# A change to a kernel

A Trainium2 kernel in raw Bass. Each change is traced through the code before it is run; then its result is given, and at the end why.

## The inputs

From the reference program:

~~~python
D_MODEL = 1024
BATCH = 1
SEQ = 256
DEPTH = 2
DEC_BATCH = 8
DEC_SEQ = 16
PAST_LEN = 128
CHUNK = 64
N_META = 16
MIX_WIDTH = D_MODEL
ATTN_WIDTH = MIX_WIDTH // 2
POOL_WIDTH = MIX_WIDTH - ATTN_WIDTH
HEAD_DIM = 64
N_HEADS = ATTN_WIDTH // (2 * HEAD_DIM)
POOL_WINDOWS = (2, 4, 8, 16)
N_POOL_GROUPS = len(POOL_WINDOWS)
POOL_GROUP_WIDTH = POOL_WIDTH // N_POOL_GROUPS
POOL_STATE = max(POOL_WINDOWS) - 1
IN_COLS = 3 * ATTN_WIDTH + POOL_WIDTH
N_EXPERTS = 16
N_EXPERT_GROUPS = 4
EXPERTS_PER_GROUP = N_EXPERTS // N_EXPERT_GROUPS
TOP_K = 2
D_EXPERT = D_MODEL // 2
Q_BLOCK = 128
ALPHA = (2 * DEPTH) ** 0.25
BETA = (8 * DEPTH) ** -0.25
LN_EPS = 1e-5
kernel_name = 'hybrid_stream_diffattn_pool_grouped_moe'
_drawn_inputs = setup_inputs
def setup_inputs(seed: int = 0) -> dict:
    key = jax.random.key(seed)
    ks = jax.random.split(key, 24)
    f32 = jnp.float32
    def nrm(k, shape, scale):
        return jax.random.normal(k, shape, f32) * scale
    v_col_scale = jnp.ones((IN_COLS,), f32).at[2 * ATTN_WIDTH:3 * ATTN_WIDTH].set(BETA)
    return {
        'x_prompt': nrm(ks[0], (BATCH, SEQ, D_MODEL), 1.0),
        'x_sample': nrm(ks[1], (DEC_BATCH, DEC_SEQ, D_MODEL), 1.0),
        'cache_k': nrm(ks[2], (DEPTH, DEC_BATCH, PAST_LEN, N_HEADS, 2 * HEAD_DIM), 1.0),
        'cache_v': nrm(ks[3], (DEPTH, DEC_BATCH, PAST_LEN, N_HEADS, 2 * HEAD_DIM), BETA),
        'state_pool': nrm(ks[4], (DEPTH, DEC_BATCH, POOL_STATE, POOL_WIDTH), 1.0),
        'meta_tokens': nrm(ks[5], (N_META, D_MODEL), 1.0),
        'ln_in_g': 1.0 + nrm(ks[6], (D_MODEL,), 0.05),
        'ln_in_b': nrm(ks[7], (D_MODEL,), 0.02),
        'w_in': nrm(ks[8], (DEPTH, D_MODEL, IN_COLS), D_MODEL ** -0.5) * v_col_scale,
        'lambda_qk': nrm(ks[9], (DEPTH, 4, HEAD_DIM), 0.1),
        'subln_w': 1.0 + nrm(ks[10], (DEPTH, 2 * HEAD_DIM), 0.05),
        'w_pool': nrm(ks[11], (DEPTH, N_POOL_GROUPS, POOL_GROUP_WIDTH, POOL_GROUP_WIDTH), POOL_GROUP_WIDTH ** -0.5),
        'pool_scale': 1.0 + nrm(ks[12], (DEPTH, POOL_WIDTH), 0.1),
        'w_out': nrm(ks[13], (DEPTH, MIX_WIDTH, D_MODEL), MIX_WIDTH ** -0.5 * BETA),
        'ln1_g': 1.0 + nrm(ks[14], (DEPTH, D_MODEL), 0.05),
        'ln1_b': nrm(ks[15], (DEPTH, D_MODEL), 0.02),
        'router_w': nrm(ks[16], (D_MODEL, N_EXPERTS), D_MODEL ** -0.5),
        'router_b': nrm(ks[17], (N_EXPERTS,), 0.01),
        'w_gate': nrm(ks[18], (DEPTH, N_EXPERTS, D_MODEL, D_EXPERT), D_MODEL ** -0.5),
        'w_up': nrm(ks[19], (DEPTH, N_EXPERTS, D_MODEL, D_EXPERT), D_MODEL ** -0.5),
        'w_down': nrm(ks[20], (DEPTH, N_EXPERTS, D_EXPERT, D_MODEL), D_EXPERT ** -0.5 * BETA),
        'ln2_g': 1.0 + nrm(ks[21], (DEPTH, D_MODEL), 0.05),
        'ln2_b': nrm(ks[22], (DEPTH, D_MODEL), 0.02),
    }
def setup_inputs(seed=0):
    import zlib
    import numpy as np
    out = dict(_drawn_inputs(seed))
    spreads = {}
    factors = {}
    for name, (base, spread) in spreads.items():
        noise = np.random.default_rng([zlib.crc32(name.encode()), seed]).standard_normal(out[name].shape)
        drawn = base * np.exp(spread * noise) if base else spread * noise
        out[name] = __import__('jax').numpy.asarray(drawn.astype(out[name].dtype))
    for name, factor in factors.items():
        out[name] = (out[name] * factor).astype(out[name].dtype)
    return out
~~~

## The kernel

This version passes the check below. Parts that the changes do not touch are left out, as marked.

~~~python
from contextlib import ExitStack
import numpy as np
import concourse.bass as bass
from concourse import mybir
F32 = mybir.dt.float32
F32R = mybir.dt.float32r
I32 = mybir.dt.int32
U32 = mybir.dt.uint32
ALU = mybir.AluOpType
ACT = mybir.ActivationFunctionType
X = mybir.AxisListType.X
DEPTH, D, NMETA, SEQ, DB, DS, PAST = 2, 1024, 16, 256, 8, 16, 128
P = 128
# ... lines 14 to 16 left out
NTOK = NMETA + SEQ + DB * DS
# ... lines 18 to 38 left out
C_ID, C_LN, C_HALF, C_EARLY = 0, 128, 128 + 16 * NORMS, 130 + 16 * NORMS
C_TRI = C_EARLY
# ... lines 41 to 89 left out
UNITS = [[(kind, h) for h in range(HEADS) for kind in ("frames0", "frames1", "decode")] for _ in range(DEPTH)]
# ... lines 91 to 122 left out
TASK = [{(kind, n): i for i, (kind, n, _) in enumerate(tasks)} for tasks in TASKS]
# ... lines 124 to 127 left out
def program(nc, t, o):
    ctx = ExitStack()
    with ctx:
# ... lines 131 to 139 left out
        PS = ctx.enter_context(nc.psum_tensor("PS", [P, 8, 512], F32))
# ... lines 141 to 144 left out
        CT = sb("CT", [P, C_END - 0])
# ... lines 146 to 156 left out
        ident, tri, ones = (CT[:, c:c + P] for c in (C_ID, C_TRI, C_ONE))
# ... lines 158 to 207 left out
        w_hi = [rounded(f"w_hi{i}", buf, at, SUB) for i, (buf, at) in
# ... lines 209 to 236 left out
        TURN_BANKS = [(4, 7), (2, 3), (5, 6), (1, 1)]
# ... lines 238 to 252 left out
        dve_step, pool_step, act_step = sem("dve_step"), sem("pool_step"), sem("act_step")
# ... lines 254 to 288 left out
        comb = sem("combined")
# ... lines 290 to 354 left out
        def rank_bank(l, n):
            return 4 if n + 1 == len(order(LN1[l])) else 5
# ... lines 357 to 359 left out
        DVE_TURNS = 4
# ... lines 361 to 368 left out
        def turn_rows(n, half, rows):
            at = turn_at(n, 4 * half)
            rows_wide = PS[:, TURN_BANKS[n][half], :].rearrange("p (k n) -> p k n", k=4)
            return rows_wide[:, :, at:at + rows]
# ... lines 373 to 377 left out
        def _(sp):
# ... lines 379 to 405 left out
                    load_up(l, 0, 0, E0, [projected] * 2)
                    sp.wait_ge(*projected)
                    load(4, expert_pairs(t["w_up"], l, 1))
                    sp.wait_ge(xg_in[1], 16 * (PAIRS * rb + 1))
                    load_down(l, 1, 2, E0 + 1, projected)
                    load_up(l, 2, 0, E0 + 2, [None] * 2)
                else:
                    load_up(l, 0, 0, E0, [None] * 2)
                    load_up(l, 1, 3, E0 + 1, [None] * 2)
                    load_down(l, 0, 5, E0, None)
                    load_up(l, 2, 0, E0 + 2, [None] * 2)
                    load_down(l, 1, 2, E0 + 1, None)
                load_up(l, 3, 3, E0 + 3, [None] * 2)
                load_down(l, 2, 5, E0 + 2, None)
                with sp.Fori(2, PAIRS) as i:
                    e = 2 * i
                    load_up(l, e, 0, E0 + e, [None] * 2)
                    load_down(l, e - 1, 2, E0 + e - 1, None)
                    load_up(l, e + 1, 3, E0 + e + 1, [None] * 2)
                    load_down(l, e, 5, E0 + e, None)
            def load_in(l, s, more, rb):
                if l > 0:
                    last = [(up_used, 128 * more + 116), (up_used, 128 * more + 120), (down_used, 64 * rb),
                            (up_used, 128 * more + 124)]
                    sp.wait_ge(*last[s])
                load(s, t["w_in"][l, :, s * 512:(s + 1) * 512].rearrange("(k p) n -> p k n", p=P))
            rb = 0
            sp.dma_start(H[:, 0, :], t["x_prompt"][0, 0:P, :]).then_inc(x_in[0], 16)
            sp.dma_start(H[:, 1, :], t["x_prompt"][0, P:2 * P, :]).then_inc(x_in[1], 16)
            sp.dma_start(H[0:NMETA, 3, :], t["meta_tokens"]).then_inc(x_in[3], 16)
            sp.dma_start(H[:, 2, :], t["x_sample"].rearrange("b t n -> (b t) n")).then_inc(x_in[2], 16)
            for l in range(DEPTH):
                if l > 0:
                    for j in range(4):
                        sp.wait_ge(y_in[j], 32 * l)
                for s in (1, 3, 2) if l > 0 else range(4):
                    load_in(l, s, more if l > 0 else 0, rb)
                    if l == 0 and s == 0:
                        for k, row in ((0, t["ln_in_g"]), (1, t["ln_in_b"])):
                            sp.dma_start(gb[:, k, :], row.partition_broadcast(P)).then_inc(gb_in, 16)
                        sp.dma_start(lq.rearrange("p l n -> p (l n)"),
                                     t["lambda_qk"].rearrange("l i d -> (l i d)").partition_broadcast(P)
                                     ).then_inc(lq_in, 16)
                        sp.dma_start(CT[:, C_EARLY:C_END], t["table"][:, C_EARLY:C_END]).then_inc(consts_in, 16)
                for half, s in enumerate(OUT_SLOT):
                    sp.wait_ge(proj_ps, 16 * l + 1 + max(POS[4 * s + c] for c in range(4)))
                    load(s, t["w_out"][l, :, 512 * half:512 * half + 512].rearrange("(k p) n -> p k n", p=P))
                    if l == 0:
                        if half == 0:
                            sp.wait_ge(zeros_set, 1)
                        sp.dma_start(ys[half][0:768, :].rearrange("(a p) n -> p a n", p=64),
                                     zeros.unsqueeze(1).broadcast_to([64, 12, D])).then_inc(ys_zero, 16)
                        sp.dma_start(ys[half][768:2 * NTOK, :], zeros[0:32]).then_inc(ys_zero, 16)
                round_(l, 16 * rb, True)
                sp.wait_ge(routed, l + 1)
                more = sp.value_load(more_rounds[0:1, 0:1], min_val=0, max_val=3)
                R = more + 1
                with sp.If(more > 0):
                    with sp.Fori(1, R) as r:
                        load_down(l, NE - 1, 2, 16 * (rb + r) - 1, None)
                        round_(l, 16 * (rb + r), False)
                rb = rb + R
                if l + 1 < DEPTH:
                    load_in(l + 1, 0, more, rb)
                load_down(l, NE - 1, 2, 16 * rb - 1, None)
                sp.wait_ge(xt_ps, 16 * rb)
                for k, row in ((0, t["ln2_g"][l]), (1, t["ln2_b"][l])):
                    sp.dma_start(gb_two[:, k, :], row.partition_broadcast(P)).then_inc(gb_in, 16)
            for j in tiles_of(DEPTH - 1):
                dst = o["y_prompt"][0, P * j:P * (j + 1), :] if j < 2 else o["y_sample"].rearrange("b t n -> (b t) n")
                if j < 2:
                    sp.wait_ge(h_done, ln_count(LN2[-1], j))
                    sp.dma_start(dst, H[:, j, :]).then_inc(y_out, 16)
                    continue
                for half in range(2):
                    sp.wait_ge(h_done, ln_count(LN2[-1], j) + half)
                    sp.dma_start(dst[:, 512 * half:512 * (half + 1)], H[:, j, 512 * half:512 * (half + 1)]
                                 ).then_inc(y_out, 16)
            sp.wait_ge(y_out, 64)
        @block.tensor
# ... lines 486 to 491 stand in the diff
                if n >= 2:
                    pe.wait_ge(hx_dve, n - 1)
                    pe.wait_ge(hx_act, n - 1)
                for ks in (range(DVE_TURNS), range(DVE_TURNS, KT)):
                    for k in ks:
                        bank, at = turned_at(0, n, k)
                        mm = pe.transpose(PS[:, bank, at:at + TN[j]], Z2[n % 2][0:TN[j], k * P:(k + 1) * P],
                                          ident[0:TN[j], 0:TN[j]])
                    mm.then_inc(hx_ps, 1)
            def turn_sum(l, n):
                q = LN1[l]
                j = order(q)[n]
                pe.wait_ge(res_done, 4 * l + n + 1)
                pe.wait_ge(hx_dve, TURNED[q] + n)
                pe.wait_ge(hx_act, TURNED[q] + n)
                for ks in (range(DVE_TURNS), range(DVE_TURNS, KT)):
                    for k in ks:
                        bank, at = turned_at(q, n, k)
                        mm = pe.transpose(PS[:, bank, at:at + TN[j]], H[0:TN[j], j, k * P:(k + 1) * P],
                                          ident[0:TN[j], 0:TN[j]])
                    mm.then_inc(hx_ps, 1)
            def turn_h(l, n):
                j = order(LN2[l])[n]
                pe.wait_ge(h_gained, n + 1)
                pe.wait_ge(diag_done, n + 1)
                if n == 2:
                    pe.wait_ge(comb, 3 * (l + 1))
                for k in range(KT):
                    at = turn_at(n, k)
                    mm = pe.matmul(PS[:, TURN_BANKS[n][k // 4], at:at + TN[j]], H[0:TN[j], j, k * P:(k + 1) * P],
                                   diag[n][0:TN[j], 0:TN[j]], start=True, stop=True)
                mm.then_inc(h_turned, 1)
            def logits(l, n):
                j, q = order(LN1[l])[n], LN1[l]
                pe.wait_ge(hx_dve, TURNED[q] + n + 1)
                pe.wait_ge(hx_act, TURNED[q] + n + 1)
                if n >= 1:
                    pe.wait_ge(ex_done, 4 * l + n)
                for k in range(KT):
                    mm = pe.matmul(PS[0:TN[j], 4, 0:NE], FT[:, k, TC[j]:TC[j] + TN[j]], rwg[:, k, :], start=(k == 0),
                                   stop=(k == KT - 1))
                mm.then_inc(lg_ps, 1)
            def rank(l, n):
                tiles = order(LN1[l])
                j = tiles[n]
                bank = rank_bank(l, n)
                pe.wait_ge(ex_done, 4 * l + n + 1)
                if n >= 1:
                    pe.wait_ge(rank_read, 4 * l + n)
                pe.wait_ge(mask_done, 4 * l + n)
                for m in range(n):
                    i = tiles[m]
                    pe.matmul(PS[0:TN[j], bank, 64:64 + NE], ones[0:TN[i], 0:TN[j]], mask[0:TN[i], i, :], start=(m == 0),
                              stop=False)
                pe.wait_ge(mask_done, 4 * l + n + 1)
                pe.matmul(PS[0:TN[j], bank, 64:64 + NE], tri[0:TN[j], 0:TN[j]], mask[0:TN[j], j, :], start=(n == 0),
                          stop=True).then_inc(rank_ps, 1)
            def index_part(l, n, bank, wide):
                tiles = order(LN1[l])
                j = tiles[n]
                if wide:
                    pe.wait_ge(shared, 4 * l + n + 1)
                c = slice(0, (3 if wide else 2) * NE)
                for k in range(2):
                    mm = pe.matmul(PS[:, bank, c], hot[k][0:TN[j], j, :], vals[0:TN[j], j, k, c],
                                   start=(n == 0 and k == 0), stop=(n == len(tiles) - 1 and k == 1),
                                   skip_group_check=True)
                return mm
            def last_share(l):
                last = len(order(LN1[l])) - 1
                for n in (last - 1, last):
                    j = order(LN1[l])[n]
                    pe.wait_ge(shared, 4 * l + n + 1)
                    for k in range(2):
                        mm = pe.matmul(PS[:, 5, 0:NE], hot[k][0:TN[j], j, :], vals[0:TN[j], j, k, 2 * NE:3 * NE],
                                       start=(n < last and k == 0), stop=(n == last and k == 1))
                mm.then_inc(share_ps, 1)
            def task_bank(l, i):
                if i >= 2:
                    e, n = emptied(l, i - 2)
                    pe.wait_ge(task_act if e == "act" else task_dve, n)
                return 4 + i % 2
            def term(n, a, b, c, start=False, stop=False):
                for k in range(KT):
                    mm = pe.matmul(PS[:, n % 2, c], a[:, k, :], b[:, k, c], start=(start and k == 0),
                                   stop=(stop and k == KT - 1))
# ... lines 578 to 584 stand in the diff
                    pe.wait_ge(wp_hi_done, 16 * l + 1)
                    term(0, wp(0), FThi, c, start=True)
                    turn_h(l - 1, 3)
                    pe.wait_ge(wp_lo_done, 16 * l + 1)
                    term(0, list(w_chunk(CHUNK_ORDER[0]))[1], FThi, c)
                    pe.wait_ge(ft_lo[l], 4)
                    term(0, wp(0), FTlo, c, stop=True).then_inc(proj_ps, 1)
                    pe.wait_ge(ft_lo[l], 5)
                    proj(l, CHUNK_ORDER[1])
                    return
                early, late, whole = slice(0, TC[2]), slice(TC[2], NTOK), slice(0, NTOK)
                hi = [wp(n) for n in range(2)]
                lo = [list(w_chunk(CHUNK_ORDER[n]))[1] for n in range(2)]
                pe.wait_ge(ft_hi, 4 * l + 3)
                pe.wait_ge(wp_hi_done, 16 * l + 1)
                term(0, hi[0], FThi, early, start=True)
                pe.wait_ge(wp_lo_done, 16 * l + 1)
                term(0, lo[0], FThi, early)
                pe.wait_ge(ft_lo[l], 3)
                term(0, hi[0], FTlo, early, stop=True)
                pe.wait_ge(wp_hi_done, 16 * l + 2)
                pe.wait_ge(ft_hi, 4 * l + 4)
                term(1, hi[1], FThi, whole, start=True)
                pe.wait_ge(wp_lo_done, 16 * l + 2)
                term(1, lo[1], FThi, whole)
                term(0, hi[0], FThi, late, start=True)
                term(0, lo[0], FThi, late)
                pe.wait_ge(ft_lo[l], 4)
                term(0, hi[0], FTlo, late, stop=True).then_inc(proj_ps, 1)
                term(1, hi[1], FTlo, whole, stop=True).then_inc(proj_ps, 1)
            def proj(l, m):
                n = POS[m]
                if n >= 2:
                    pe.wait_ge(proj_sb, 16 * l + n - 1)
                hi, lo, c = wp(n), list(w_chunk(m))[1], slice(first_column(l, m), WIDE if l > 0 else NTOK)
                pe.wait_ge(wp_hi_done, 16 * l + n + 1)
                term(n, hi, FThi, c, start=True)
                pe.wait_ge(wp_lo_done, 16 * l + n + 1)
                term(n, lo, FThi, c)
                pe.wait_ge(ft_lo[l], 5 if l > 0 else 4)
                term(n, hi, FTlo, c, stop=True).then_inc(proj_ps, 1)
            def state_turned(l):
                bank = task_bank(l, TASK[l]["state", 0])
                pe.wait_ge(state_in, 16 * (l + 1))
                for g in range(4):
                    mm = pe.transpose(PS[:, bank, g * 120:(g + 1) * 120], spin[0:120, g * P:(g + 1) * P],
                                      ident[0:120, 0:120])
                mm.then_inc(task_ps, 1)
            def rows_turned(l, kind, h):
                bank = task_bank(l, TASK[l][kind, h])
                c, src = {"v": (V_, vT), "u": (U_, D4[:, h, :])}[kind]
                pe.wait_ge(proj_sb, 16 * l + POS[chunk_of(c, h)] + 1)
                for y, x in enumerate((1, 2) if kind == "u" else range(4)):
                    mm = pe.transpose(PS[0:TN[x], bank, y * P:(y + 1) * P], src[:, TC[x]:TC[x] + TN[x]], ident)
                mm.then_inc(task_ps, 1)
            def pooled(l, g):
                bank = task_bank(l, TASK[l]["pm", g])
                if g == 0:
                    pe.wait_ge(wpool_in, 16 * (l + 1))
                pe.wait_ge(d4_done, 4 * l + g + 1)
                if g == 1:
                    pe.wait_ge(rw_gained, l + 1)
                    pe.matmul(PS[:, bank, NTOK:NTOK + 2 * NE], ones, rw_sum[:, :, :].rearrange("p k e -> p (k e)"),
                              start=True, stop=True)
                pe.matmul(PS[:, bank, 0:NTOK], wpool[:, g, :], D4[:, g, :], start=True, stop=True).then_inc(task_ps, 1)
            def scores(l, i):
                kind, h = UNITS[l][i]
                if i >= 1:
                    pe.wait_ge(score_max, BASE[l] + i)
                if kind == "frames0":
                    pe.wait_ge(proj_sb, 16 * l + POS[chunk_of(K_, h)] + 1)
                if kind == "decode":
                    pe.wait_ge(ck_in, 16 * (HEADS * l + h + 1))
                    pe.wait_ge(qz_done, HEADS * l + h + 1)
                    for odd in range(2):
                        for c in range(DB // 2):
                            for m in range(2):
                                r = slice(64 * m, 64 * m + 64)
                                pe.matmul(PS[32 * c:32 * c + 32, 2 + m, 0:P], qz[r, h, c, odd, :],
                                          ck[r, 2 * c + odd, :], start=(odd == 0), stop=(odd == 1),
                                          skip_group_check=True)
# ... lines 666 to 679 left out
            def w_blocks(l, i):
# ... lines 681 to 683 left out
                if kind == "frames1" or kind == "frames0":
                    nb = 2 if kind == "frames1" else 1
                    for k in range(nb):
                        pe.transpose(PS[:, bank, k * P:(k + 1) * P], Wt[:, NMETA + k * P:NMETA + (k + 1) * P], ident)
                    mm = pe.transpose(PS[0:NMETA, bank, nb * P:(nb + 1) * P], Wt[:, 0:NMETA], ident)
                elif kind == "decode":
                    for k in range(2):
                        mm = pe.transpose(PS[:, bank, k * P:(k + 1) * P], Wt[:, k * P:(k + 1) * P], ident)
                else:
                    for g in range(HEADS):
                        mm = pe.transpose(PS[0:NMETA, bank, g * NMETA:(g + 1) * NMETA],
                                          Wt[0:NMETA, g * NMETA:(g + 1) * NMETA], ident[0:NMETA, 0:NMETA])
                mm.then_inc(task_ps, 1)
            def av(l, i):
# ... lines 698 to 711 left out
                else:
                    pe.matmul(out, wt[:, 1, :], V[:, 2, hs], start=True, stop=False, skip_group_check=True)
                    pe.wait_ge(cv_in, 16 * (HEADS * l + h + 1))
                    for b in range(DB):
                        r = b // 2 * 32
                        mm = pe.matmul(PS[r:r + 32, bank, 0:P], WTz[:, 32 * b:32 * b + 32], cv[:, b, :], start=False,
                                       stop=(b % 2 == 1), skip_group_check=True)
# ... lines 719 to 728 left out
            def o_turned(l, i):
                bank = task_bank(l, TASK[l]["o", i])
                pe.wait_ge(o_scaled, BASE[l] + i + 1)
                if UNITS[l][i][0] == "meta":
                    for g in range(HEADS):
                        mm = pe.transpose(PS[:, bank, g * NMETA:(g + 1) * NMETA], Om[:, g, :],
                                          ident[0:NMETA, 0:NMETA])
                else:
                    mm = pe.transpose(PS[:, bank, 0:P], Osb[i % 2], ident)
# ... lines 738 to 777 left out
                    out_early(l, j)
                    if 3 <= j:
                        av(l, j - 3)
                    h = j // 3
                    if h < HEADS:
                        if j % 3 == 1:
                            rows_turned(l, "u", h)
                        elif j % 3 == 2:
                            rows_turned(l, "v", h)
                    if j in POOLED_AT:
                        pooled(l, POOLED_AT[j])
                    if j < n:
                        scores(l, j)
                    if 2 <= j < n + 2:
                        w_blocks(l, j - 2)
                    if 4 <= j:
                        o_turned(l, j - 4)
                pe.wait_ge(xo_lo, xo_count(l, "frames0"))
                out_part(l, 0, (3,), last=True)
                if l == 0:
                    meta_av(l, 12)
            def out_proj(l):
                tiles = order(LN1[l])
                out_part(l, 1, (0, 1), halves=(1,), first=True)
                out_part(l, 1, (4, 5))
                pe.wait_ge(o_scaled, BASE[l] + 12)
                o_turned(l, 11)
                turn_sum(l, 0)
                out_part(l, 1, (6,))
                logits(l, 0)
                out_part(l, 1, (7,))
                if l == 0:
                    o_turned(l, 12)
                pe.wait_ge(xo_lo, xo_count(l, "frames1"))
                out_part(l, 1, (2, 3), last=True)
                for n in range(2, len(tiles)):
                    pe.wait_ge(res_done, 4 * l + n - 1)
                    pe.wait_ge(xo_lo, xo_count(l, "decode" if n == 2 else "meta"))
                    out_part(l, n, (4, 5, 6), first=True)
                    turn_sum(l, n - 1)
                    rank(l, n - 2)
                    out_part(l, n, (7,))
                    logits(l, n - 1)
                    out_part(l, n, (0, 1))
                    out_part(l, n, (2, 3), last=True)
            def first_x(l, n):
                tiles = order(LN1[l])
                j = tiles[n]
                pe.wait_ge(h_done, ln_count(LN1[l], n))
                pe.wait_ge(seat0_done, 4 * l + n + 1)
                for k in range(KT):
                    mm = pe.matmul(PS[:, 2 + k // 4, k % 4 * P:(k % 4 + 1) * P], H[0:TN[j], j, k * P:(k + 1) * P],
                                   seat0[0:TN[j], j, :], start=(n == 0 and k % 4 == 0), stop=(n + 1 == len(tiles)),
                                   skip_group_check=True)
                    if n + 1 == len(tiles) and k == KT // 2 - 1:
                        mm.then_inc(xt_half_ps, 1)
                return mm
            def keys_turned(l, heads):
                pe.wait_ge(res_done, 4 * l + len(order(LN1[l])) - 1)
                for h in heads:
                    if h >= 1:
                        pe.wait_ge(k_kept, HEADS * l + h)
                    bank = key_bank(l)
                    for x in range(4):
                        mm = pe.transpose(PS[0:TN[x], bank, x * P:(x + 1) * P], kT[:, h, TC[x]:TC[x] + TN[x]], ident)
                    mm.then_inc(k_turned, 1)
            def route(l):
                last = len(order(LN1[l])) - 1
                pe.wait_ge(hx_dve, TURNED[LN1[l]] + last)
                pe.wait_ge(hx_act, TURNED[LN1[l]] + last)
                rank(l, last - 1)
                first_x(l, 0)
                turn_sum(l, last)
                keys_turned(l, (0,))
                logits(l, last)
                for n in range(1, last - 1):
                    first_x(l, n)
                pe.wait_ge(hot_done, 4 * l + last - 1)
                for n in range(last - 1):
                    index_part(l, n, key_bank(l) + 1, True)
# ... lines 858 to 863 stand in the diff
                pe.wait_ge(hot_done, 4 * l + last + 1)
                index_part(l, last - 1, key_bank(l) + 1, False)
                index_part(l, last, key_bank(l) + 1, False).then_inc(idx_ps, 1)
            def moe_round(l, rb, r, seated):
                def turn_x(i, par):
                    E = 16 * (rb + r) + 2 * i + par
                    gathered = PAIRS * (rb + r) + i + 1
                    pe.wait_ge(xg_in[par], 16 * (gathered - l - 1 if par == 0 else gathered))
                    if not (isinstance(i, int) and i == 0 and par == 0):
                        pe.wait_ge(xt_lo, E)
                    for k in range(KT):
                        mm = pe.transpose(PS[:, 2 + k // 4, k % 4 * P:(k % 4 + 1) * P],
                                          xg[par][:, k * P:(k + 1) * P], ident)
                    mm.then_inc(xt_ps, 1)
                def up_half(i, par, n, js, by_halves=False):
                    E = 16 * (rb + r) + 2 * i + par
                    for j in js:
                        lo = quarter(3 * par + n, j)[1]
                        if by_halves and j == 0:
                            pe.wait_ge(xt_half_hi, l + 1)
                        if by_halves and j == 2:
                            pe.wait_ge(xt_hi, E + 1)
                        pe.wait_ge(up_hi, 8 * E + 4 * n + j + 1)
                        for x in (x_hi[par], x_lo[par]):
                            if by_halves and j == 0 and x is x_lo[par]:
                                pe.wait_ge(xt_half_lo, l + 1)
                            elif n == 0 and j == (2 if by_halves else 0) and x is x_lo[par]:
                                pe.wait_ge(xt_lo, E + 1)
                            for k in range(2):
                                c = (2 * j + k) * P
                                pe.matmul(PS[:, n, :], x[:, c:c + P], w_hi[j][:, k * 512:(k + 1) * 512],
                                          start=(j == 0 and k == 0 and x is x_hi[par]), stop=False)
                        pe.wait_ge(up_lo, 8 * E + 4 * n + j + 1)
                        for k in range(2):
                            c = (2 * j + k) * P
                            mm = pe.matmul(PS[:, n, :], x_hi[par][:, c:c + P], lo[:, k * 512:(k + 1) * 512],
                                           start=False, stop=(j == 3 and k == 1))
                        mm.then_inc(up_used, 1)
                def up(i, par, first):
                    E = 16 * (rb + r) + 2 * i + par
                    pe.wait_ge(xt_hi, E + 1)
                    if not first:
                        pe.wait_ge(hid_done, E)
                    up_half(i, par, 0, range(4))
                    up_half(i, par, 1, range(4))
                def turn_hid(i, par, first):
                    E = 16 * (rb + r) + 2 * i + par
                    pe.wait_ge(hid_done, E + 1)
                    if not first:
                        pe.wait_ge(ht_lo, E)
                    for k in range(4):
                        mm = pe.transpose(PS[:, 4, k * P:(k + 1) * P], hid[:, k * P:(k + 1) * P], ident)
                    mm.then_inc(ht_ps, 1)
                def down(i, par, first, js=range(4), hidden=(h_hi, h_lo), bank=5):
                    E = 16 * (rb + r) + 2 * i + par
                    pe.wait_ge(ht_hi, E + 1)
                    pe.wait_ge(ht_lo, E + 1)
                    if bank == 0:
                        pe.wait_ge(hid_done, E + 1)
                    elif not first:
                        pe.wait_ge(o_sb, E)
                    if bank == 0 and seated:
                        js = range(2)
                    for j in js:
                        lo = quarter(5 if par == 0 else 2, j)[1]
                        c = slice(j * P, (j + 1) * P)
                        pe.wait_ge(down_hi, 4 * E + j + 1)
                        for h in hidden:
                            for half in range(2):
                                pe.matmul(PS[:, bank + half, :], h[:, c], w_hi[j][:, half * 512:(half + 1) * 512],
                                          start=(j == 0 and h is hidden[0]), stop=False)
                        pe.wait_ge(down_lo, 4 * E + j + 1)
                        for half in range(2):
                            mm = pe.matmul(PS[:, bank + half, :], hidden[0][:, c], lo[:, half * 512:(half + 1) * 512],
                                           start=False, stop=(j == 3))
                        mm.then_inc(down_used, 1)
                    if bank == 0 and seated:
                        down_end(E, bank)
                def down_end(E, bank):
                    for half in range(2):
# ... lines 944 to 955 left out
                def seats_turned():
                    pe.wait_ge(seat_end_done, l + 1)
                    for e in range(2):
                        for j in tiles_of(l):
                            mm = pe.transpose(PS[:, 2 + e, j * P:j * P + TN[j]], seat_end[e][0:TN[j], j, :],
                                              ident[0:TN[j], 0:TN[j]])
                    mm.then_inc(spread_ps, 1)
                def end_sum(n, e):
                    j = order(LN2[l])[n]
                    for half in range(2):
                        for x in (ob_hi[e], ob_lo[e]):
                            if e == 1 and n == 0:
                                pe.wait_ge(*((end_hi, 3 * l + 2 + half) if x is ob_hi[1] else (end_lo, 2 * l + 1 + half)))
                            mm = pe.matmul(PS[0:TN[j], SUM_BANKS[n] + half, :], spread[:, e, j * P:j * P + TN[j]],
                                           x[:, half * 512:(half + 1) * 512], start=(e == 0 and x is ob_hi[0]),
                                           stop=(e == 1 and x is ob_lo[1]))
                    if e == 1:
                        mm.then_inc(sum_ps, 1)
                def end_sums():
                    pe.wait_ge(spread_sb, l + 1)
                    pe.wait_ge(end_hi, 3 * l + 1)
                    pe.wait_ge(o_sb, 16 * rb + 15)
                    end_sum(0, 0)
                    end_sum(0, 1)
                    end_sum(1, 0)
                    end_sum(1, 1)
                    pe.wait_ge(o_sb, 16 * rb + 16)
                    for n in range(2, len(order(LN2[l]))):
                        if n == 3:
                            pe.wait_ge(first_kept, 1)
                        end_sum(n, 0)
                        end_sum(n, 1)
                def first_ups():
                    E = 16 * (rb + r)
                    if not seated:
                        pe.wait_ge(xt_hi, E + 1)
                    up_half(0, 0, 0, range(4), by_halves=seated)
                    up_half(0, 0, 1, range(2))
                    turn_x(0, 1)
                    up_half(0, 0, 1, range(2, 4))
                    pe.wait_ge(xt_hi, E + 2)
                    pe.wait_ge(silu_done, E + 1)
                    up_half(0, 1, 0, range(2))
                    turn_hid(0, 0, True)
                    if seated:
                        last_share(l)
                    up_half(0, 1, 0, range(2, 4))
                    up_half(0, 1, 1, range(4))
                def pair(i, first, last):
                    if first:
                        first_ups()
                    else:
                        up(i, 0, False)
                        turn_x(i, 1)
                        down(i - 1, 1, False)
                        turn_hid(i, 0, False)
                        up(i, 1, False)
                    if last and seated:
                        seats_turned()
                    if not last:
                        turn_x(i + 1, 0)
                    if last:
                        down(i, 0, False, range(2))
                        turn_hid(i, 1, False)
                        down(i, 0, False, range(2, 4))
                    else:
                        down(i, 0, first)
                        turn_hid(i, 1, False)
                if not seated:
                    turn_x(0, 0)
                pair(0, True, False)
                with pe.Fori(1, PAIRS - 1) as i:
                    pair(i, False, False)
                pair(PAIRS - 1, False, True)
                down(PAIRS - 1, 1, False, hidden=(h_hi_end, h_lo_end), bank=0)
                if seated:
                    end_sums()
                    pe.wait_ge(routed, l + 1)
                    return pe.value_load(more_rounds[0:1, 0:1], min_val=0, max_val=3)
            def other_rounds(l, rb, R):
                pe.wait_ge(sum_kept[l], len(tiles_of(l)))
                with pe.Fori(1, R) as r:
                    pe.wait_ge(idx_in, rb + r - l)
                    for n in range(len(order(LN1[l]))):
                        mm = index_part(l, n, 7, True)
                    mm.then_inc(idx_ps, 1)
# ... lines 1042 to 1048 stand in the diff
                route(l)
                more = moe_round(l, rb, 0, True)
                if l + 1 == DEPTH:
                    with pe.If(more > 0):
                        other_rounds(l, rb, more + 1)
                    return
                with pe.If(more < 1):
                    turn_h(l, 0)
                    turn_h(l, 1)
                    layer(l + 1, rb + 1)
                with pe.Else():
                    R = more + 1
                    other_rounds(l, rb, R)
                    turn_h(l, 0)
                    turn_h(l, 1)
                    layer(l + 1, rb + R)
            layer(0, 0)
        @block.vector
        def _(dve):
            steps = [0]
            def did(ins):
                steps[0] += 1
                ins.then_inc(dve_step, 1)
                return steps[0]
            def after(n):
                dve.wait_ge(dve_step, n)
            def then(ins):
                after(did(ins))
            def ln_front(q, j):
                n = TN[j]
                st = stats[0:n, j, :]
                for half in range(2):
                    c = did(dve.bn_stats(st[:, 6 * half:6 * half + 6], H[0:n, j, half * 512:(half + 1) * 512]))
                after(c)
                then(dve.bn_aggr(st[:, 12:14], st[:, 0:12]))
                dve.tensor_scalar(st[:, 14:15], st[:, 13:14], EPS, None, ALU.add).then_inc(ln_var, 1)
            def ln_z(n):
                j = order(0)[n]
                rows = TN[j]
                st = stats[0:rows, j, :]
                dve.wait_ge(ln_rstd, n + 1)
                if n >= 2:
                    dve.wait_ge(hx_ps, 2 * n - 2)
                dve.tensor_scalar(Z2[n % 2][0:rows], H[0:rows, j, :], st[:, 12:13], st[:, 15:16], ALU.subtract,
                                  ALU.mult).then_inc(z_done, 1)
            def ln_h_gain(q, n, out):
                j = order(q)[n]
                if n == 0:
                    dve.wait_ge(gb_in, 32 * (q + 1))
                return did(dve.scalar_tensor_tensor(out, H[0:TN[j], j, :], stats[0:TN[j], j, 12:13],
                                                    gb[0:TN[j], 0, :], ALU.subtract, ALU.mult))
            def ln_h_shift(q, n, src, gained_at):
                j = order(q)[n]
                after(gained_at)
                dve.scalar_tensor_tensor(H[0:TN[j], j, :], src, stats[0:TN[j], j, 15:16], gb[0:TN[j], 1, :], ALU.mult,
                                         ALU.add).then_inc(h_done, 1)
            def turned_h(n):
                j = order(0)[n]
                dve.wait_ge(hx_ps, 2 * n + 1)
                if n == 0:
                    dve.wait_ge(early_in, 16)
                for k in range(DVE_TURNS):
                    c = C_LN + k
                    bank, at = turned_at(0, n, k)
                    last = dve.tensor_scalar(FT[:, k, TC[j]:TC[j] + TN[j]], PS[:, bank, at:at + TN[j]],
                                             CT[:, c:c + 1], CT[:, c + KT:c + KT + 1], ALU.mult, ALU.add)
                last.then_inc(hx_dve, 1)
            def turned_sum(q, n):
                j = order(q)[n]
                dve.wait_ge(hx_ps, 2 * (TURNED[q] + n) + 1)
                bank, _ = turned_at(q, n, 0)
                dve.tensor_copy(FT[:, 0:DVE_TURNS, TC[j]:TC[j] + TN[j]],
                                PS[:, bank, :].rearrange("p (k n) -> p k n", k=DVE_TURNS)[:, :, 0:TN[j]]
                                ).then_inc(hx_dve, 1)
            def router_gained(l):
                q = LN1[l]
                for out, c in ((rwg, C_LN + 16 * q), (rwb, C_LN + 16 * q + KT)):
                    last = did(dve.tensor_tensor(out[:, :, :], rw, CT[:, c:c + KT].unsqueeze(2).broadcast_to([P, KT, NE]),
                                                 ALU.mult))
                after(last)
# ... lines 1129 to 1289 left out
            def seat(l, n):
                j = order(LN1[l])[n]
                p = slice(0, TN[j])
                rank = PS[p, rank_bank(l, n), 64:64 + NE]
# ... lines 1294 to 1486 left out
            def mean_taken(l, n):
# ... lines 1488 to 1491 left out
                dve.sem_inc(first_kept if n == 0 else comb, 1)
# ... lines 1493 to 1529 left out
            def turned_rest(l, n):
# ... lines 1531 to 1533 left out
                for half, bank in enumerate(TURN_BANKS[n]):
# ... lines 1535 to 1618 left out
            for l in range(DEPTH):
# ... lines 1620 to 1642 left out
                tiles = order(q)
                for n, j in enumerate(tiles):
# ... lines 1645 to 1648 left out
                    last = n + 1 == len(tiles)
# ... lines 1650 to 1662 left out
                    if n + 1 < len(tiles):
# ... lines 1664 to 1682 left out
                seat(l, len(tiles) - 1)
# ... lines 1684 to 1694 left out
        def _(act):
# ... lines 1696 to 1710 left out
            def turned_sum(q, n):
                j = order(q)[n]
                act.wait_ge(hx_ps, 2 * (TURNED[q] + n) + 2)
                bank, _ = turned_at(q, n, DVE_TURNS)
# ... lines 1715 to 1717 left out
            def turned_h(n):
                j = order(0)[n]
                act.wait_ge(hx_ps, 2 * n + 2)
                for k in range(DVE_TURNS, KT):
                    c = C_LN + k
                    bank, at = turned_at(0, n, k)
                    last = act.activation(FT[:, k, TC[j]:TC[j] + TN[j]], PS[:, bank, at:at + TN[j]],
# ... lines 1725 to 1752 left out
            def diagonal(l, n):
# ... lines 1754 to 1756 left out
                act.activation(diag[n][p, 0:TN[j]], ident[p, 0:TN[j]], ACT.Copy, scale=stats[p, j, 15:16]
# ... lines 1758 to 1762 left out
            def turned_hi(l, n):
# ... lines 1764 to 1766 left out
                for half, bank in enumerate(TURN_BANKS[n]):
# ... lines 1768 to 1771 left out
            def proj(l, m):
# ... lines 1773 to 1777 left out
                at = slice(first_column(l, m), NTOK)
                if l > 0:
                    act.activation(shift_cols[:, n:n + 1], PS[:, n % 2, NTOK:NTOK + 1], ACT.Copy).then_inc(shift_in, 1)
                    act.wait_ge(shift_in, n + 1)
                    act.activation(dst[:, at], PS[:, n % 2, at], ACT.Identity,
                                   bias=shift_cols[:, n:n + 1]).then_inc(proj_sb, 1)
                else:
                    act.activation(dst[:, at], PS[:, n % 2, at], ACT.Copy).then_inc(proj_sb, 1)
# ... lines 1786 to 1789 left out
            def state_kept(l):
                bank, _ = task(l, "state", 0)
# ... lines 1792 to 1834 left out
            def pooled(l, g):
                bank, _ = task(l, "pm", g)
# ... lines 1837 to 1855 left out
            def squared(l, i):
                if UNITS[l][i][0] == "meta":
                    bank, _ = task(l, "meta_av", i)
# ... lines 1859 to 1868 left out
            def mixed(l, i):
                kind, h = UNITS[l][i]
                bank, _ = task(l, "o", i)
# ... lines 1872 to 1878 left out
            def wo_split(l, rb, half, quarter):
                s = OUT_SLOT[half]
                w, hi, _ = wo(half, quarter)
# ... lines 1882 to 1888 left out
            def xo_split(l, what, task):
                x, hi, _ = xo(what)
# ... lines 1891 to 2161 left out
        def _(pool):
# ... lines 2163 to 2305 left out
            for l in range(DEPTH):
# ... lines 2307 to 2333 left out
                tiles = order(LN1[l])
                for n in range(len(tiles)):
# ... lines 2336 to 2341 left out
                    if n >= 1:
                        if n + 1 < len(tiles):
                            share(l, n - 1)
                        rows_out(l, n - 1)
                rows_out(l, len(tiles) - 1)
                share(l, len(tiles) - 2)
# ... lines 2348 to 2397 left out
def kernel(**inputs):
# ... lines 2399 to 2412 left out
    return tuple(r.results[0][f"out_{name}"] for name, _ in _OUTS)
~~~

## The check

Each version is built for the chip and then run in the instruction-level simulator with its race detector on. The run must end, and the outputs must be finite and agree with the reference within bounds. A version can fail by a data race, a semaphore race, a deadlock, NaN or inf, wrong values, a read of memory that it has not written, or a refusal by the build. The simulator fills memory that was never written with NaN and refuses most reads of bytes that still belong to an earlier tile.

## Change 1, to the kernel above

~~~diff
--- before.py
+++ after.py
@@ -486,6 +486,9 @@
         def _(pe):
             def chunk(s, use):
                 pe.wait_ge(landed[s], 16 * (use + 1))
+            def keep_busy(count, bank, at):
+                for _ in range(count):
+                    pe.matmul(PS[:, bank, at:at + P], ident, ident, start=True, stop=True, skip_group_check=True)
             def turn_z(n):
                 j = order(0)[n]
                 pe.wait_ge(z_done, n + 1)
@@ -578,7 +581,10 @@
                 return mm
             def first_two(l):
                 if l > 0:
+                    pe.wait_ge(comb, 3 * l)
+                    keep_busy(4, TURN_BANKS[2][0], 0)
                     turn_h(l - 1, 2)
+                    keep_busy(4, 0, 0)
                     pe.wait_ge(ft_hi, 4 * l + 3)
                     pe.wait_ge(bias_hi, 1)
                     c = slice(first_column(l, CHUNK_ORDER[0]), WIDE)
@@ -858,6 +864,7 @@
                 keys_turned(l, (1,))
                 first_x(l, last - 1)
                 keys_turned(l, (2,))
+                keep_busy(5, rank_bank(l, last), 2 * P)
                 rank(l, last)
                 keys_turned(l, (3,))
                 first_x(l, last).then_inc(xt_ps, 1)
@@ -1042,7 +1049,9 @@
                     moe_round(l, rb, r, False)
             pe.wait_ge(early_in, 16)
             for n in range(4):
+                keep_busy((9, 3, 8, 6)[n], 7, 0)
                 turn_z(n)
+            keep_busy(3, 7, 0)
             def layer(l, rb):
                 attention(l, rb)
                 out_proj(l)
~~~

### Trace

1. Hunks in order.
- H1 adds `keep_busy(count, bank, at)`: TensorE matmuls `ident` × `ident` into `PS[:, bank, at:at + P]`, `start=True`, no semaphore increment.
- H2, `first_two` for l = 1: `pe.wait_ge(comb, 3)`, four matmuls into bank `TURN_BANKS[2][0]` = 5, columns 0:128, before `turn_h(0, 2)`; four into bank 0, columns 0:128, after it.
- H3, `route`: five matmuls into `rank_bank(l, last)` = 4, columns 256:384, before `rank(l, last)`.
- H4, prologue: 9, 3, 8, 6 matmuls into bank 7, columns 0:128, before `turn_z(0..3)`, three more after.

2. H1 legality. Both operands are fp32 SBUF slices `CT[:, 0:128]`; the output is 128 fp32 columns inside one bank. `ident` lies below `C_EARLY`, and `pe.wait_ge(early_in, 16)` precedes the first call. No count changes, since nothing increments.

3. H4. Do the prologue transposes or their readers use bank 7? `turn_z` writes `turned_at(0, n, k)`, whose definition is left out. `keep_busy` for n = 1 runs directly after `turn_z(0)` with no wait on `hx_dve` or `hx_act`, while `turned_h(0)` reads after `hx_ps` ≥ 1 and 2. If tile 0's banks included 7, this would be a race. `turn_z` waits for n − 1 before trip n ≥ 2, so two bank sets alternate; which four banks is not printed. No printed line puts a prologue reader on bank 7.

4. H2, bank 5. `turn_h(l, n)` has `if n == 2: pe.wait_ge(comb, 3 * (l + 1))`; for `turn_h(0, 2)` that is 3, the same value as the new `3 * l` with l = 1. The guard that frees banks 5 and 6 is therefore repeated ahead of the dummy writes. `turn_h` has two more waits that the dummies do not get: `h_gained` ≥ 3 and `diag_done` ≥ 3. They gate the operands `H` and `diag[2]`. The earlier `down` results in banks 5, 6 are closed by `pe.wait_ge(o_sb, 16 * rb + 16)` in `end_sums`. `SUM_BANKS` is left out; `comb` is raised by `mean_taken` for n ≥ 1, three tiles, reaching 3.

5. Data in bank 5: `turn_h(0, 2)` follows with `start=True` on every block, and the Trainium skill (PSUM — Partial Sum Buffer) states that matmuls complete in program order, so the real values land last. Readers take only `at:at + rows` through `turn_rows`.

6. H2, bank 0. Last TensorE writes: the final `down(..., bank=0)` and possibly `end_sum`. The final down result is read before `pe.wait_ge(o_sb, 16 * rb + 16)`: with rb = 0, E = 15, count 16. A sum held in bank 0 is covered by `comb` ≥ 3 for n ≥ 1 and, on the same vector queue, `first_kept` for n = 0. `turn_h(0, 0..2)` use banks 4, 7, 2, 3, 5, 6, never 0. The skipped waits `ft_hi` and `bias_hi` gate the operand `FThi`. `term(0, wp(0), FThi, c, start=True)` then clears the bank's bits and overwrites `c`, and ScalarE `proj` reads only from `first_column`. Closed by the `comb` wait.

7. H3, bank 4. Users in `route`: `logits(l, last)` writes `PS[0:TN[j], 4, 0:NE]`; its reader raises `ex_done`. `rank(l, last)` begins with `pe.wait_ge(ex_done, 4 * l + n + 1)`, for l = 0, last = 3, value 4. The dummy matmuls are issued before this wait. Is any earlier wait a substitute? Between `logits(l, last)` and the new call for l = 0: `first_x(1)` waits `h_done` and `seat0_done` ≥ 2; `hot_done` ≥ `4 * l + last - 1` = 2; `index_part` waits `shared` ≥ 1, 2; `keys_turned(l, (1,))` waits `res_done` ≥ 3 and `k_kept` ≥ 1; `first_x(2)` waits `h_done` and `seat0_done` ≥ 3; `keys_turned(l, (2,))` waits `res_done` ≥ 3 and `k_kept` ≥ 2. All name tiles 0 to 2 or keys; none names the last tile's logits.

8. Could they imply it transitively? Only if one of these semaphores, such as `seat0_done` = 3 or `k_kept` = 2, is raised after the logits read, on the reader's queue or on another engine behind a wait that covers the read. Those lines are left out. In `out_proj` TensorE issues `logits(l, n - 1)` just after `rank(l, n - 2)`, so either queue order is possible.

9. What kind of conflict? The dummy columns 256:384 are disjoint from 0:16, so no byte is shared. The Trainium skill (PSUM — Partial Sum Buffer) states that a different address in the same bank and quadrant still collides. The dummies write all 128 partitions. The existence of `rank_bank` points the same way: non-last ranks go to bank 5, and only the last rank, guarded by `ex_done`, uses bank 4. `logits` also waits `ex_done` for the previous tile. The new writes bypass this guard.

10. Bits in bank 4: the `logits` group has stopped before the dummies; `rank` opens with `start=(m == 0)`. The index group accumulates in `key_bank(l) + 1`, left out; were it 4, the existing `logits` and `rank` starts would already break it. `first_x` accumulates in banks 2, 3. Values stay intact.

11. Weighing. No deadlock or value fault appears. The printed lines show a TensorE write to bank 4 moved ahead of the only wait covering the read of the last logits. An unprinted transitive order through `k_kept` or `seat0_done` could close it, and bank 7 in the prologue is a second open place. The forecast is a PSUM bank race.

Verdict before the run: it fails with a data race (chance of passing: 45 in 100).

### Result

The version failed with a data race.

~~~text
PsumBankConflict: PSUM bank conflict (core 0): PE WRITE(PS) and the earlier DVE READ(PS) both use PSUM bank 4, partitions 0-31, and nothing orders them: the earlier instruction is DVE instruction #338 and engine PE is only synchronized with DVE instructions through #334.
Prior Instruction I-10672 : DVE TensorScalarPtr wait:S[dve_step]>=192 out=[dt.float32@lgt_set:[[16, 16], [1, 16]]] in=[dt.float32@PS_set+2048:[[4096, 16], [1, 16]], dt.float32@stats_set+63:[[64, 16], [1, 1]], dt.float32@offset_set:[[16, 16], [1, 16]]] op0=AluOpType.mult reverse0=False op1=AluOpType.subtract reverse1=False apply_transpose=False is_tensor_scalar_addr=False is_scalar_tensor_tensor=True is_tensor_tensor_scan=False negate_second_output=False  update:S[dve_step]++1
Current Instruction I-1991 :  PE Matmult out=[dt.float32@PS_set+2304:[[4096, 128], [1, 128]]] in=[dt.float32@CT_set:[[1616, 128], [1, 128]], dt.float32@CT_set:[[1616, 128], [1, 128]]] start_tensor_calc=True stop_tensor_calc=True tile_size=(128, 128) tile_position=(0, 0) 
~~~

## Trying a fix

Step 7 found it. `PS_set+2304` is bank 4, column 256, the dummy output; `PS_set+2048` is the 16-row logits read, DVE #338. PE's waits reach only #334. The dummies must follow `rank`'s `ex_done` wait, yet still precede its final mask wait.

~~~diff
--- before.py
+++ after.py
@@ -543,4 +543,6 @@
                     pe.wait_ge(rank_read, 4 * l + n)
                 pe.wait_ge(mask_done, 4 * l + n)
+                if n + 1 == len(tiles):
+                    keep_busy(5, bank, 2 * P)
                 for m in range(n):
                     i = tiles[m]
@@ -865,5 +867,4 @@
                 first_x(l, last - 1)
                 keys_turned(l, (2,))
-                keep_busy(5, rank_bank(l, last), 2 * P)
                 rank(l, last)
                 keys_turned(l, (3,))
~~~

The five matmuls now follow `ex_done` ≥ 4 for l = 0, so the logits read is finished, and `rank` still overwrites its own columns afterwards. No semaphore count changes, and both layers are covered. The remaining risk is the code not yet reached: the dummies in banks 5 and 0 of `first_two`, whose only new guard is `comb`. `SUM_BANKS` is unprinted, so a second conflict there is possible but less likely than a pass. Chance of passing: 84 in 100.

The patched version passed the check.

The patch cures the reported conflict and keeps all five matmuls; the patched version was not run on a chip. "must follow `rank`'s `ex_done` wait" and "so the logits read is finished" go further than the run: `rank_read` and the first `mask_done` wait also precede the dummies, and the increments are unprinted. What it gives up is filler during these three waits; the passage before the final `mask_done` wait remains.

## Why change 1 failed

The deciding rule comes from the Trainium skill (PSUM — Partial Sum Buffer): two engines that access one bank × quadrant at the same time collide, even on disjoint columns. Here the quadrant is partitions 0-31.

Before the change, the first write to bank 4 after `logits(l, last)` on the printed lines was that of `rank`, behind its waits on `ex_done`, `rank_read` and `mask_done`. The increments of these semaphores are not printed, so the run does not show which of them orders the write after the read. On a chip an overlap would raise `PSUM_COLLISION` and can give the reader wrong logits (not run).

The trace in hindsight. Step 7 decided it, and step 9 supplied the bank × quadrant rule. One clause of step 7 is not borne out: it says the reader of the logits raises `ex_done`, but I-10672 updates `dve_step`, and the increment of `ex_done` is not printed. Step 11 called `ex_done` the only wait covering the read, which the runs do not show, since the patched version also places the matmuls below `rank_read` and the first `mask_done` wait. Step 10 says that an existing `logits` start would break an index group in bank 4. On the printed lines `index_part` first runs after `logits(l, last)`, so only the start of `rank(l, last)` falls inside that group. Step 8 rested on left-out lines; the message settles it: no transitive order through `seat0_done` or `k_kept` reaches DVE #338. Steps 3, 4, 6 and 10 also rested on left-out lines (`turned_at`, `SUM_BANKS`, the body of `mean_taken`, `key_bank`). The patched version keeps the prologue writes to bank 7 and the `first_two` writes to banks 5 and 0 unchanged, so the checker finds no conflict there; that says nothing about the chip.

To carry over. When a filler matmul is added into spare columns of a PSUM bank, check that every VectorE or ScalarE read or write of that bank × quadrant is ordered either before it or after it. A filler placed just before the function that holds the ordering wait bypasses that wait.
